# A change to a kernel

A Trainium2 kernel in raw Bass. Each change is traced through the code before it is run; then its result is given, and at the end why.

## The inputs

From the reference program:

~~~python
D_MODEL = 1024
BATCH = 1
SEQ = 2048
DEPTH = 1
DEC_BATCH = 8
DEC_SEQ = 4
PAST_LEN = 16384
PAGE_SIZE = 128
MIX_WIDTH = D_MODEL
N_MIXERS = 4
GROUP_WIDTH = MIX_WIDTH // N_MIXERS
N_SUB = 4
SUB_DIM = GROUP_WIDTH // N_SUB
POOL_WINDOWS = (2, 4, 8, 16)
POOL_BUF = max(POOL_WINDOWS) - 1
CONV_WIDTH = 31
SHORT_WIDTH = 3
CHUNK = 128
D_FF = 4 * D_MODEL
EPS = 1e-6
IN_WIDTH = GROUP_WIDTH * (1 + 2 + 2 + 3)
kernel_name = "hybrid_parallel_pool_conv_sgu_shortconv_step"
_drawn_inputs = setup_inputs
def setup_inputs(seed: int = 0) -> dict:
    key = jax.random.key(seed)
    ks = jax.random.split(key, 24)
    def nrm(k, shape, scale):
        return jax.random.normal(k, shape, jnp.float32) * scale
    return {
        "x_prompt": nrm(ks[0], (BATCH, SEQ, D_MODEL), 1.0),
        "x_sample": nrm(ks[1], (DEC_BATCH, DEC_SEQ, D_MODEL), 1.0),
        "state_pool": nrm(ks[2], (DEPTH, DEC_BATCH, POOL_BUF, GROUP_WIDTH), 1.0),
        "state_conv": nrm(ks[3], (DEPTH, DEC_BATCH, CONV_WIDTH - 1, GROUP_WIDTH), 0.5),
        "state_short": nrm(ks[4], (DEPTH, DEC_BATCH, SHORT_WIDTH - 1, GROUP_WIDTH), 1.0),
        "norm_mix_pre": 1.0 + nrm(ks[5], (DEPTH, D_MODEL), 0.1),
        "norm_mix_post": 1.0 + nrm(ks[6], (DEPTH, D_MODEL), 0.1),
        "norm_ffn_pre": 1.0 + nrm(ks[7], (DEPTH, D_MODEL), 0.1),
        "norm_ffn_post": 1.0 + nrm(ks[8], (DEPTH, D_MODEL), 0.1),
        "w_in": nrm(ks[9], (DEPTH, D_MODEL, IN_WIDTH), D_MODEL ** -0.5),
        "w_out": nrm(ks[10], (DEPTH, MIX_WIDTH, D_MODEL), MIX_WIDTH ** -0.5),
        "w_pool": nrm(ks[11], (DEPTH, N_SUB, SUB_DIM, SUB_DIM), SUB_DIM ** -0.5),
        "pool_scale": 1.0 + nrm(ks[12], (DEPTH, GROUP_WIDTH), 0.1),
        "conv_w": nrm(ks[13], (DEPTH, CONV_WIDTH, GROUP_WIDTH), CONV_WIDTH ** -0.5),
        "conv_b": nrm(ks[14], (DEPTH, GROUP_WIDTH), 0.01),
        "conv_ln_g": 1.0 + nrm(ks[15], (DEPTH, GROUP_WIDTH), 0.1),
        "conv_ln_b": nrm(ks[16], (DEPTH, GROUP_WIDTH), 0.01),
        "sgu_ln_g": 1.0 + nrm(ks[17], (DEPTH, GROUP_WIDTH), 0.1),
        "sgu_ln_b": nrm(ks[18], (DEPTH, GROUP_WIDTH), 0.01),
        "sgu_w": nrm(ks[19], (DEPTH, N_SUB, CHUNK, CHUNK), CHUNK ** -0.5),
        "sgu_b": 1.0 + nrm(ks[20], (DEPTH, N_SUB, CHUNK), 0.1),
        "short_w": nrm(ks[21], (DEPTH, SHORT_WIDTH, GROUP_WIDTH), SHORT_WIDTH ** -0.5),
        "w_ffn_up": nrm(ks[22], (DEPTH, D_MODEL, D_FF), D_MODEL ** -0.5),
        "w_ffn_down": nrm(ks[23], (DEPTH, D_FF, D_MODEL), D_FF ** -0.5),
    }
def setup_inputs(seed=0):
    import zlib
    import numpy as np
    out = dict(_drawn_inputs(seed))
    spreads = {}
    factors = {'conv_b': 8.0, 'conv_ln_b': 8.0, 'sgu_ln_b': 5.711}
    for name, (base, spread) in spreads.items():
        noise = np.random.default_rng([zlib.crc32(name.encode()), seed]).standard_normal(out[name].shape)
        drawn = base * np.exp(spread * noise) if base else spread * noise
        out[name] = __import__('jax').numpy.asarray(drawn.astype(out[name].dtype))
    for name, factor in factors.items():
        out[name] = (out[name] * factor).astype(out[name].dtype)
    return out
~~~

## The kernel

This version passes the check below. Parts that the changes do not touch are left out, as marked.

~~~python
import concourse.bass as bass
from concourse import mybir
from contextlib import ExitStack
def hybrid_trunk_step(nc, x_prompt, x_sample, state_pool, state_conv, state_short, g_mix_pre, g_mix_post,
                      g_ffn_pre, g_ffn_post, w_in, w_out, w_pool, pool_scale, conv_w, conv_b, conv_ln_g,
                      conv_ln_b, sgu_ln_g, sgu_ln_b, sgu_w, sgu_b, short_w, w_up, w_down,
                      y_prompt, y_sample, new_pool_p, new_pool_s, new_conv_p, new_conv_s,
                      new_short_p, new_short_s, chunk_v_s):
    fp32, f32r, bf16 = mybir.dt.float32, mybir.dt.float32r, mybir.dt.bfloat16
    ALU, ACT, AX = mybir.AluOpType, mybir.ActivationFunctionType, mybir.AxisListType
    PE, DVE, SC, GP = nc.tensor, nc.vector, nc.scalar, nc.gpsimd
    P = 128
    D = x_prompt.shape[2]
# ... lines 14 to 16 left out
    K = D // P
    GW = D // 4
    PC = 256
    NP = D // PC
    N1 = 512
    NB = SEQ // N1
    CH = P
    NCH = N1 // CH
# ... lines 25 to 27 left out
    Q = w_up.shape[2] // D
    EPS = 1e-6
    HEAD = 64
# ... lines 31 to 33 left out
    NI = len(COLS)
    order = [("I", b, 0, jj) for b in range(NB) for jj in range(NI)] + [("O", 0, 0, p) for p in range(NP)]
    for b in range(NB):
        for q in range(Q):
            order += [("U", b, q, p) for p in range(NP)]
            if q < Q - 1 or b == NB - 1:
                order += [("D", b, q, p) for p in range(NP)]
            else:
                order += [("D", b, q, 0)] + [("O", b + 1, 0, p) for p in range(NP)]
                order += [("D", b, q, p) for p in range(1, NP)]
    NPAN = len(order)
    J2 = NB * NI
# ... lines 46 to 56 left out
    def token_banks(b):
        pairs = [[(2 * i + h, (2 * i + h) * P, P) for h in range(2)] for i in range(NCH // 2)]
        return pairs if b < NB - 1 else pairs + [[(NCH, N1, NS)]]
    NRING = 6
    bank_of, wrote, freed, turn = {}, [0] * NRING, [0] * NRING, 0
    for j in range(J2, NPAN):
        kind, b, q, p = order[j]
        n_banks = 2 * len(halves(b)) if kind == "U" else len(token_banks(b))
        for i in range(n_banks):
            bank = turn % 4 if j < J2 + NP else (turn - 2 * NP + 4) % NRING
# ... lines 67 to 79 left out
    with ctx:
        def sb(name, shape, dt=fp32, to=ctx):
            return to.enter_context(nc.sbuf_tensor(name, shape, dt))
# ... lines 83 to 87 left out
        x2_d = nc.dram_tensor("x2_scratch", [T, D], fp32, kind="Internal").ap()
# ... lines 89 to 95 left out
        eps = sb("eps", [P, 1])
# ... lines 97 to 106 left out
        junk = sb("junk", [P, D], bf16)
# ... lines 108 to 115 left out
        oms = sb("oms", [P, NCH + 1, NP])
        osum = sb("osum", [P, NCH + 1])
        oroot = sb("oroot", [P, NCH + 1])
        oinv = sb("oinv", [P, NCH + 1])
# ... lines 120 to 122 left out
        yms = sb("yms", [P, NCH + 1, NP])
# ... lines 124 to 138 left out
        x_smp = sb("x_smp", [NS, D], to=p1)
        gpre = sb("gpre", [P, D], to=p1)
# ... lines 141 to 145 left out
        x0 = sb("x0", [P, NCH, D], to=p0)
        p0.close()
        conv = sb("conv", [P, 2, 2, N1], to=p1)
# ... lines 149 to 153 left out
        zs = sb("zs", [NS, 2 * D], to=p1)
# ... lines 155 to 180 left out
        o_sb = sb("o_sb", [P, NCH + 1, D], to=p2)
        mixc = sb("mixc", [P, 2, K, P], to=p2)
        x_in = sb("x_in", [P, 2, D], to=p2)
        g_mix = sb("g_mix", [P, D], to=p2)
        g_up = sb("g_up", [P, D], to=p2)
        g_out = sb("g_out", [P, D], to=p2)
        f_sb = sb("f_sb", [P, 2, D], to=p2)
# ... lines 188 to 190 left out
        f2_sb = sb("f2_sb", [P, NCH + 1, D], to=p2)
# ... lines 192 to 260 left out
        yb_done = sem("yb_done")
# ... lines 262 to 300 left out
        o_sq = sem("o_sq")
        o_sum = sem("o_sum")
        o_root = sem("o_root")
        o_inv = sem("o_inv")
# ... lines 305 to 336 left out
        def source(j):
# ... lines 338 to 342 left out
            if kind == "U":
                return w_up_v[:, :, q * D + p * PC:q * D + (p + 1) * PC]
            return w_dn_v[q][:, :, p * PC:(p + 1) * PC]
        def wait_panel(eng, j):
            if j < 0:
                return
            if j < NI:
                eng.wait_ge(zs_done, j + 1)
            elif j < J2:
                eng.wait_ge(tile_done, 2 * (j + 1))
            else:
                bank, done, _ = bank_of[j, "last"]
                eng.wait_ge(bank_done[bank], done)
        def x_tile(n):
            r = n % NCH
            if n == NCH:
                return v_n[:, :, :].rearrange("p a c -> p (a c)")
            if n < 2 * NCH:
                return x0[:, r, :]
            return raw[:, r // 2, :, :].rearrange("p k c -> p (k c)")[:, (r % 2) * D:(r % 2 + 1) * D]
        def wait_bank(eng, j, i):
            bank, done, _ = bank_of[j, i]
# ... lines 365 to 370 stand in the diff
            tiles = token_banks(b)[g]
            return tiles[0][0], tiles[-1][0] + 1
        def x_rows(b, i, n):
            if i == NCH:
                return x_sample.rearrange("b t c -> (b t) c")
            return x_prompt[0, b * N1 + i * P:b * N1 + i * P + n, :]
        def y_rows(b, i, n):
            if i == NCH:
                return y_sample.rearrange("b t c -> (b t) c")
            return y_prompt[0, b * N1 + i * P:b * N1 + i * P + n, :]
        xin_seq = []
        for b in range(NB):
            xin_seq += [("x", b, i) for i, _, _ in tiles_of(b)]
            if b > 0:
                xin_seq += [("x2", b - 1, i) for i, _, _ in tiles_of(b - 1)]
        xin_no = {key: m for m, key in enumerate(xin_seq)}
        def no(b, i):
            return TB[b] + i
# ... lines 389 to 393 left out
        def _(sp):
# ... lines 395 to 407 left out
            for j, (kind, b, q, p) in enumerate(order):
                s = j % 2
                if j not in part_no:
                    if j in (J2, J2 + 1):
# ... lines 412 to 440 left out
                if j == J2 + 1:
# ... lines 442 to 455 left out
            for i, _, n in tiles_of(NB - 1):
                sp.wait_ge(y_ready, no(NB - 1, i) + 1)
# ... lines 458 to 462 left out
        def _(pool):
            pool.dma_start(gpre[:, :], g_mix_pre[0].partition_broadcast(P)).then_inc(s_gpre, 16)
            GP.memset(ident[:, :], 0.0).then_inc(pool_init, 1)
            GP.memset(eps[:, :], EPS).then_inc(pool_init, 1)
# ... lines 467 to 491 left out
            def store(b, m, done, src):
                pool.wait_ge(done, 2 * b + 2)
                pool.dma_start(mixT_d[:, 2 * m:2 * m + 2, b * N1:(b + 1) * N1], src).then_inc(mix_st[m], 16)
            def mix_in(b, i):
                m = no(b, i)
                _, t0, n = tiles_of(b)[i]
# ... lines 498 to 505 left out
            def rows_in(what, b, i):
                m = xin_no[what, b, i]
                _, t0, n = tiles_of(b)[i]
                if m >= 2:
                    before, b0, i0 = xin_seq[m - 2]
                    pool.wait_ge(x2_ready if before == "x" else y_ready, no(b0, i0) + 1)
                if what == "x":
                    src = x_rows(b, i, n)
                else:
                    pool.wait_ge(x2_out, 16 * (no(b, i) + 1))
                    src = x2_d[b * N1 + t0:b * N1 + t0 + n, :]
                pool.dma_start(x_in[0:n, m % 2, :], src).then_inc(xin_full[m % 2], 16)
            def results(b):
                tiles = tiles_of(b)
                for i in range(2):
                    rows_in("x2", b, i)
                for i, _, n in tiles:
                    pool.wait_ge(y_ready, no(b, i) + 1)
                    pool.dma_start(y_rows(b, i, n), f2_sb[0:n, i, :]).then_inc(y_out, 16)
                    if i + 2 < len(tiles):
# ... lines 526 to 530 left out
            store(0, 0, ya_done, pool_d[:, :, :])
            for j in part_no:
# ... lines 533 to 539 left out
                if p == 0:
                    store(b - 1, 3, yd_done, c_short[:, :, :])
                if p == 4:
                    store(b - 1, 2, yc_done, u_sb[:, :, :])
                if p == 6:
                    store(b - 1, 1, yb_done, conv[:, (b - 1) % 2, :, :])
                if p == 7:
                    store(b, 0, ya_done, pool_d[:, :, :])
            pool.wait_ge(d_step, 8 + 4 * NB)
            pool.wait_ge(short_step, 4 * NB)
            pool.wait_ge(nst_tr, 2)
            for i in range(2):
                mix_in(0, i)
            store(NB - 1, 3, yd_done, c_short[:, :, :])
            pool.wait_ge(mix_st[0], MIX_ST)
            for i in range(2):
                rows_in("x", 0, i)
            pool.wait_ge(smp_tr, 1)
            pool.wait_ge(xs_ready, NCH * NB)
            pool.wait_ge(g_done, 2 * NB)
            for g, dst in ((g_mix_post, g_mix), (g_ffn_pre, g_up), (g_ffn_post, g_out)):
                pool.dma_start(dst[:, :], g[0].partition_broadcast(P)).then_inc(s_gains, 16)
# ... lines 562 to 568 stand in the diff
                        mix_in(b, i)
                    for i in range(2):
                        rows_in("x", b, i)
                for i, t0, n in tiles_of(b):
                    if b < NB - 1:
                        pool.wait_ge(x2_ready, no(b, i) + 1)
                        pool.dma_start(x2_d[b * N1 + t0:b * N1 + t0 + n, :], o_sb[0:n, i, :]).then_inc(x2_out, 16)
                    if i + 2 < len(tiles_of(b)):
                        rows_in("x", b, i + 2)
# ... lines 578 to 583 stand in the diff
        @block.scalar
        def _(act):
            def split_hi(j):
                if j >= NPAN:
                    return
                s = j % 2
                act.wait_ge(raw_full[s], 16 * raw_no[j])
                wait_panel(act, j - 2)
                if 2 <= j < NI:
                    act.wait_ge(parts_out[s], 32 * (j // 2))
                SC.activation(w_hi[:, s, :, :], raw[:, s, :, :], ACT.Copy).then_inc(hi_ready, 1)
            def x_stat(n):
                i = n % NCH
                act.wait_ge(x_full[i], 16 * (n // NCH + 1))
                act.wait_ge(x_sq, n)
                if n == NCH:
                    act.wait_ge(smp_step, 1)
# ... lines 601 to 604 left out
                SC.activation(xroot[:, i:i + 1], xms[:, i:i + 1], ACT.Sqrt, bias=eps[:, :], scale=1.0 / D)\
# ... lines 606 to 618 left out
            def v_square(b):
                act.wait_ge(v_step, 6 * b + 3)
                act.wait_ge(x_tr, 4 * NCH)
                act.wait_ge(yb_done, 2 * b)
                SC.activation(sqcv[:, :, :].rearrange("p a n -> p (a n)"), v_n[:, :, :].rearrange("p a n -> p (a n)"),
                              ACT.Square).then_inc(vsq_ready, 1)
            def v_root(b):
                act.wait_ge(v_step, 6 * b + 4)
                SC.activation(v_small[:, 2, :], v_small[:, 1, :], ACT.Sqrt, bias=eps[:, :], scale=1.0 / HEAD)\
                  .then_inc(vroot_ready, 1)
            def conv_square(b):
                for t in range(2):
                    act.wait_ge(xc_done, 2 * b + t + 1)
                    act.wait_ge(v_step, 6 * b + 4)
                    SC.activation(sqcv[:, t, :], conv[:, b % 2, t, :], ACT.Square).then_inc(sqc_ready, 1)
            def conv_root(b):
                for t in range(2):
                    act.wait_ge(var_ready, 2 * b + t + 1)
                    act.wait_ge(yb_done, 2 * b)
                    SC.activation(inv_c[:, t, :], tr[t][:, :], ACT.Sqrt, bias=eps[:, :]).then_inc(rootc_ready, 1)
            def conv_swish(b):
                for t in range(2):
                    act.wait_ge(cn_step, 4 * b + 3 + t)
                    SC.activation(sqcv[:, t, :], conv[:, b % 2, t, :], ACT.Identity, bias=col("conv_ln_b", t),
                                  scale=col("conv_ln_g", t))
                    SC.activation(inv_c[:, t, :], conv[:, b % 2, t, :], ACT.Sigmoid, bias=col("conv_ln_b", t),
                                  scale=col("conv_ln_g", t)).then_inc(sgm_ready, 1)
            act.dma_start(raw[:, 0, :, :], source(0)).then_inc(raw_full[0], 16)
            act.wait_ge(pool_init, 5)
            SC.activation(warm[:, :], eps[:, :], ACT.Sqrt)
# ... lines 649 to 652 left out
            split_hi(0)
# ... lines 654 to 661 left out
            SC.activation(sms[:, 1:2], sms[:, 0:1], ACT.Sqrt, bias=eps[0:NS, :], scale=1.0 / D).then_inc(smp_step, 1)
            split_hi(1)
# ... lines 664 to 672 left out
            for b in range(NB):
                if b > 0:
# ... lines 675 to 679 left out
                    if b == 2:
                        act.wait_ge(smp_v, 4)
                        SC.activation(vs_small[:, 2, :], vs_small[:, 1, :], ACT.Sqrt, bias=eps[0:NS, :],
                                      scale=1.0 / HEAD).then_inc(smp_vroot, 1)
# ... lines 684 to 686 left out
                if b == 0:
                    zs_part(0)
                    split_hi(2)
# ... lines 690 to 694 left out
                if b == 0:
                    zs_part(1)
                    split_hi(3)
                for t in range(2):
# ... lines 699 to 703 left out
                    SC.activation(conv[:, b % 2, t, :], g_ext[:, t, 0:N1], ACT.Identity, bias=col("conv_b", t),
                                  scale=col("conv_w", t)).then_inc(tap0, 1)
# ... lines 706 to 708 left out
                if b == 0:
                    zs_part(2)
                    split_hi(4)
# ... lines 712 to 721 left out
                if b == 0:
                    zs_part(3)
                    split_hi(5)
# ... lines 725 to 745 left out
                if b == 0:
                    zs_part(4)
                    split_hi(6)
# ... lines 749 to 756 left out
                for t in range(2):
# ... lines 758 to 760 left out
                    SC.activation(c_short[:, t, :], ch_ext[:, t, 0:N1], ACT.Copy, scale=col("short_w", t))\
# ... lines 762 to 765 left out
                if b == 0:
                    zs_part(5)
                    split_hi(7)
                for t in range(2):
                    act.wait_ge(pool_ready, 2 * b + t + 1)
                    SC.activation(pool_d[:, t, :], tr[t][:, :], ACT.Copy, scale=col("pool_scale", t)).then_inc(ya_done, 1)
# ... lines 772 to 782 left out
                if b == NB - 1:
                    split_hi(J2)
# ... lines 785 to 789 left out
                        for i in range(2):
                            h_hi(NCH * (b + 1) + 2 * t + i)
                if b == 0:
                    zs_part(7)
            def mix_part(b, i):
                m = no(b, i)
                _, t0, n = tiles_of(b)[i]
                act.wait_ge(mix_full[m % 2], 16 * (m // 2 + 1))
                if b == 0:
                    act.wait_ge(tile_done, 2 * J2 - 1 + i // 2)
                else:
                    wait_panel(act, index("U", b - 1, Q - 1, NP - 1))
                SC.activation(act_hi[:, :, t0:t0 + n], mixc[:, m % 2, :, 0:n], ACT.Copy).then_inc(mix_hi, 1)
            def o_squares(j, i):
                _, b, _, p = order[j]
                bank, _, free = bank_of[j, i]
                act.wait_ge(bank_free[bank], free + 1)
                for tile, _, n in token_banks(b)[i]:
# ... lines 808 to 817 stand in the diff
                act.wait_ge(x2_ready, m + 1)
                if m > 0:
                    act.wait_ge(x2_sq, m)
                else:
                    act.wait_ge(x_sq, NCH * NB)
                SC.activation(junk[0:n, :], o_sb[0:n, i, :], ACT.Square, accum_out=fms[0:n, i:i + 1]).then_inc(x2_sq, 1)
                act.wait_ge(x2_sq, m + 1)
                SC.activation(froot[0:n, i:i + 1], fms[0:n, i:i + 1], ACT.Sqrt, bias=eps[0:n, :], scale=1.0 / D)\
                  .then_inc(f_root, 1)
            def f_part(b, i):
                m = no(b, i)
                _, t0, n = tiles_of(b)[i]
                for hh in range(2):
                    act.wait_ge(f_tr, 2 * m + hh + 1)
                    SC.activation(act_hi[:, 4 * hh:4 * hh + 4, t0:t0 + n],
                                  tr[hh][:, :].rearrange("p (k t) -> p k t", k=4)[:, :, 0:n], ACT.Copy).then_inc(f_hi, 1)
            def squared_relu(j, i):
                _, b, q, p = order[j]
# ... lines 836 to 848 left out
            def d_copy(j, i):
                _, b, q, p = order[j]
                bank = bank_of[j, i][0]
                tiles = token_banks(b)[i]
                tile, n, nt = tiles[0][0], tiles[0][2], len(tiles)
# ... lines 854 to 861 left out
                SC.activation(f2_sb[0:n, tile:tile + nt, p * PC:(p + 1) * PC],
                              mm[bank][0:n, 0:nt * PC].rearrange("p (h c) -> p h c", h=nt), ACT.Copy)\
                  .then_inc(bank_free[bank], 1)
            def y_squares(j, i):
# ... lines 866 to 868 left out
                for tile, _, n in token_banks(b)[i]:
                    act.wait_ge(y_sq, NP * no(b, 0) + p * len(tiles_of(b)) + tile)
                    SC.activation(junk_y[0:n, :], f2_sb[0:n, tile, p * PC:(p + 1) * PC], ACT.Square,
                                  accum_out=yms[0:n, tile, p:p + 1]).then_inc(y_sq, 1)
            def y_root_of(b, g=0):
                a, e = y_span(b, g)
                act.wait_ge(y_sum, b + g + 1)
                SC.activation(yroot[:, a:e], ysum[:, a:e], ACT.Sqrt, bias=eps[:, :], scale=1.0 / D).then_inc(y_root, 1)
            def u_panel(j):
                _, b, q, p = order[j]
                n = 2 * len(halves(b))
                for i in range(n):
                    if i == n - 1 and p < NP - 1:
                        split_hi(j + 2)
                    squared_relu(j, i)
                if p == NP - 1:
                    split_hi(j + 2)
            def token_panel(j, piece):
                _, b, q, p = order[j]
                n = len(token_banks(b))
                for i in range(n):
                    if i == n - 1:
                        split_hi(j + 2)
                    piece(j, i)
            def d_piece(j, i):
                if order[j][2] == 0:
                    d_copy(j, i)
# ... lines 896 to 908 stand in the diff
                o_root_of(b)
                x2_stat(b, 0)
                x2_stat(b, 1)
                y_squares(j1, 0)
                split_hi(j1 + 2)
                x2_stat(b, 2)
                y_squares(j1, 1)
                f_part(b, 0)
                x2_stat(b, 3)
                y_squares(j1 + 1, 0)
                f_part(b, 1)
                split_hi(j1 + 3)
                y_squares(j1 + 1, 1)
                f_part(b, 2)
                if tail:
                    x2_stat(b, NCH)
                y_squares(j1 + 2, 0)
                f_part(b, 3)
                split_hi(j1 + 4)
                y_squares(j1 + 2, 1)
                if tail:
                    f_part(b, NCH)
            b = NB - 1
            for i in range(NCH):
                mix_part(0, i)
            split_hi(J2 + 1)
            v_square(b)
            v_root(b)
            token_panel(J2, o_squares)
            token_panel(J2 + 1, o_squares)
# ... lines 939 to 947 stand in the diff
                    SC.activation(pool_ds[:, t, :], tr[0][:, t * NS:(t + 1) * NS], ACT.Copy, scale=col("pool_scale", t))\
                      .then_inc(smp_y[0], 1)
            def sample_conv_square():
                for t in range(2):
                    act.wait_ge(smp_xc, t + 1)
                    SC.activation(csq_s[:, t, :], conv_s[:, t, :], ACT.Square).then_inc(smp_sq, 1)
            def sample_conv_root():
                for t in range(2):
                    act.wait_ge(smp_var, 2)
                    SC.activation(cinv_s[:, t, :], tr[1][:, t * NS:(t + 1) * NS], ACT.Sqrt, bias=eps[:, :])\
                      .then_inc(smp_rc, 1)
            def sample_swish():
                for t in range(2):
                    act.wait_ge(smp_cn, 3 + t)
                    SC.activation(csq_s[:, t, :], conv_s[:, t, :], ACT.Identity, bias=col("conv_ln_b", t),
                                  scale=col("conv_ln_g", t))
                    SC.activation(cinv_s[:, t, :], conv_s[:, t, :], ACT.Sigmoid, bias=col("conv_ln_b", t),
                                  scale=col("conv_ln_g", t)).then_inc(smp_sgm, 1)
            for b in range(NB):
                for q in range(Q):
                    for p in range(NP):
# ... lines 969 to 979 left out
                    if q < Q - 1:
                        for p in range(NP):
                            token_panel(index("D", b, q, p), d_piece)
                    elif b == NB - 1:
                        for p in range(NP - 1):
                            token_panel(index("D", b, q, p), d_piece)
# ... lines 986 to 988 left out
                    else:
                        j = index("D", b, q, 0)
                        for i in range(len(tiles_of(b + 1))):
                            mix_part(b + 1, i)
                        token_panel(j, y_squares)
                        for p in range(NP):
                            token_panel(j + 1 + p, o_squares)
                        f_between(b + 1)
        @block.vector
        def _(dve):
            def split_lo(j):
                if j >= NPAN:
                    return
                s = j % 2
                dve.wait_ge(hi_ready, split_no[j])
                if 2 <= j < NI:
                    dve.wait_ge(parts_out[s], 32 * (j // 2))
                DVE.tensor_tensor(w_lo[:, s, :, :], raw[:, s, :, :], w_hi[:, s, :, :].bitcast(fp32), ALU.subtract)\
                   .then_inc(lo_ready, 1)
# ... lines 1008 to 1010 left out
            DVE.memset(oms[:, :, :], 0.0).then_inc(dve_init, 1)
# ... lines 1012 to 1020 left out
            def x_norm(n):
# ... lines 1022 to 1024 left out
                DVE.reciprocal(xinv[:, i:i + 1], xroot[:, i:i + 1]).then_inc(x_inv, 1)
# ... lines 1026 to 1036 left out
            def tap(b, k):
                for t in range(2):
# ... lines 1039 to 1042 left out
                    c = conv[:, b % 2, t, :]
                    DVE.scalar_tensor_tensor(out=c, in0=g_ext[:, t, k:k + N1], scalar=col("conv_w", 2 * k + t), in1=c,
                                             op0=ALU.mult, op1=ALU.add).then_inc(conv_step, 1)
# ... lines 1046 to 1048 left out
            def v_centre(b):
# ... lines 1050 to 1053 left out
                DVE.tensor_reduce(v_small[:, 0, :], src, AX.X, ALU.add).then_inc(v_step, 1)
# ... lines 1055 to 1058 left out
                DVE.tensor_tensor(vv, src, v_small[:, 1, :].unsqueeze(2).to_broadcast([P, 4 * NCH, HEAD]), ALU.add)\
                   .then_inc(v_step, 1)
            def v_sum(b):
                sq = sqcv[:, :, :].rearrange("p a n -> p (a n)").rearrange("p (g d) -> p g d", d=HEAD)
                dve.wait_ge(vsq_ready, b + 1)
                DVE.tensor_reduce(v_small[:, 1, :], sq, AX.X, ALU.add).then_inc(v_step, 1)
            def v_scale(b):
                vv = v_n[:, :, :].rearrange("p a (h d) -> p (a h) d", d=HEAD)
                dve.wait_ge(vroot_ready, b + 1)
                DVE.reciprocal(v_small[:, 0, :], v_small[:, 2, :]).then_inc(v_step, 1)
# ... lines 1069 to 1071 left out
            def centre(b):
                for t in range(2):
                    dve.wait_ge(mean_ready, 2 * b + t + 1)
                    DVE.tensor_tensor(conv[:, b % 2, t, :], conv[:, b % 2, t, :], tr[t][:, :], ALU.subtract)\
                       .then_inc(xc_done, 1)
            def conv_scale(b):
                for t in range(2):
                    dve.wait_ge(rootc_ready, 2 * b + t + 1)
                    DVE.reciprocal(inv_c[:, t, :], inv_c[:, t, :]).then_inc(cn_step, 1)
                for t in range(2):
                    dve.wait_ge(cn_step, 4 * b + t + 1)
                    DVE.tensor_tensor(conv[:, b % 2, t, :], conv[:, b % 2, t, :], inv_c[:, t, :], ALU.mult)\
                       .then_inc(cn_step, 1)
            def conv_out(b):
                for t in range(2):
                    dve.wait_ge(sgm_ready, 2 * b + t + 1)
                    DVE.tensor_tensor(conv[:, b % 2, t, :], sqcv[:, t, :], inv_c[:, t, :], ALU.mult).then_inc(yb_done, 1)
            def gate(b):
                v = "p (c t) -> p c t"
                for t in range(2):
                    dve.wait_ge(sgu_ready, 2 * b + t + 1)
                    DVE.scalar_tensor_tensor(out=s_gate[:, t, :].rearrange(v, c=NCH),
                                             in0=mm[4 + t][:, :].rearrange(v, c=NCH), scalar=col("sgu_ln_g", t),
                                             in1=bias2[:, t, :].unsqueeze(1).to_broadcast([P, NCH, CH]),
                                             op0=ALU.mult, op1=ALU.add).then_inc(s_done, 1)
# ... lines 1097 to 1099 left out
            def windows(b):
# ... lines 1101 to 1105 left out
                for i, (a, out, src, t, lo, sh) in enumerate(plan):
# ... lines 1107 to 1110 left out
                    DVE.tensor_tensor(win[pr, out, lo:L], x[:, lo:L], x[:, lo - sh:L - sh], ALU.add).then_inc(pool_step, 1)
# ... lines 1112 to 1149 left out
            def short(b):
                for k in range(1, STAPS):
                    for t in range(2):
# ... lines 1153 to 1156 left out
                        DVE.scalar_tensor_tensor(out=c_short[:, t, :], in0=ch_ext[:, t, k:k + N1],
                                                 scalar=col("short_w", 2 * k + t), in1=c_short[:, t, :],
                                                 op0=ALU.mult, op1=ALU.add).then_inc(short_step, 1)
# ... lines 1160 to 1169 left out
            def sample_v_centre():
                src = zs[:, COLS[VV]:COLS[VV] + PC].rearrange("p (h d) -> p h d", d=HEAD)
                vv = vs_n[:, :].rearrange("p (h d) -> p h d", d=HEAD)
                DVE.tensor_reduce(vs_small[:, 0, :], src, AX.X, ALU.add).then_inc(smp_v, 1)
# ... lines 1174 to 1176 left out
                DVE.tensor_tensor(vv, src, vs_small[:, 1, :].unsqueeze(2).to_broadcast([NS, 4, HEAD]), ALU.add)\
                   .then_inc(smp_v, 1)
            def sample_v_sum():
                sq = vs_out[:, :].rearrange("p (h d) -> p h d", d=HEAD)
                dve.wait_ge(smp_vsq, 1)
                DVE.tensor_reduce(vs_small[:, 1, :], sq, AX.X, ALU.add).then_inc(smp_v, 1)
            def sample_v_scale():
                vv = vs_n[:, :].rearrange("p (h d) -> p h d", d=HEAD)
                dve.wait_ge(smp_vroot, 1)
                DVE.reciprocal(vs_small[:, 0, :], vs_small[:, 2, :]).then_inc(smp_v, 1)
# ... lines 1187 to 1192 left out
                DVE.tensor_tensor(vs_out[:, :], vs_out[:, :], sgu_bb[0:NS, :], ALU.add).then_inc(vout_done, 1)
# ... lines 1194 to 1197 left out
            split_lo(0)
# ... lines 1199 to 1203 left out
            DVE.reciprocal(sms[:, 2:3], sms[:, 1:2]).then_inc(smp_step, 1)
# ... lines 1205 to 1207 left out
            split_lo(1)
# ... lines 1209 to 1212 left out
            DVE.tensor_tensor(bias2[:, :, :], mm[4][:, 0:2 * P].rearrange("p (t n) -> p t n", t=2), sgu_bias, ALU.add)\
               .then_inc(bias_ready, 1)
            for b in range(NB):
# ... lines 1216 to 1232 left out
                else:
                    split_lo(2)
                    split_lo(3)
# ... lines 1236 to 1242 left out
                else:
                    split_lo(4)
# ... lines 1245 to 1249 left out
                else:
                    split_lo(5)
# ... lines 1252 to 1254 left out
                else:
                    split_lo(6)
                gated(b)
                short(b)
                if b == 0:
                    split_lo(7)
# ... lines 1261 to 1266 left out
                if last:
                    taps(b, range(19, 22))
                    split_lo(J2)
# ... lines 1270 to 1273 left out
                        h_lo(NCH * (b + 1) + i)
                        if i < 3:
                            tap(b, 22 + i)
            def mix_part(b, i):
                m = no(b, i)
                _, t0, n = tiles_of(b)[i]
                dve.wait_ge(mix_hi, m + 1)
                DVE.tensor_tensor(act_lo[:, :, t0:t0 + n], mixc[:, m % 2, :, 0:n],
                                  act_hi[:, :, t0:t0 + n].bitcast(fp32), ALU.subtract).then_inc(mix_lo, 1)
            def o_copy(j, i):
                _, b, _, p = order[j]
                bank = bank_of[j, i][0]
                tiles = token_banks(b)[i]
                tile, n, nt = tiles[0][0], tiles[0][2], len(tiles)
                wait_bank(dve, j, i)
                if b == 0:
                    dve.wait_ge(mix_st[3], MIX_ST)
                else:
# ... lines 1292 to 1304 stand in the diff
                n = tiles_of(b)[i][2]
                o = o_sb[0:n, i, :]
                at = xin_no["x", b, i]
                DVE.scalar_tensor_tensor(out=o, in0=o, scalar=oinv[0:n, i:i + 1], in1=g_mix[0:n, :],
                                         op0=ALU.mult, op1=ALU.mult).then_inc(o_scaled, 1)
                dve.wait_ge(o_scaled, m + 1)
                dve.wait_ge(xin_full[at % 2], 16 * (at // 2 + 1))
                DVE.tensor_tensor(o, o, x_in[0:n, at % 2, :], ALU.add).then_inc(x2_ready, 1)
            def f_tile(b, i):
                m = no(b, i)
                n = tiles_of(b)[i][2]
                dve.wait_ge(f_root, m + 1)
                DVE.reciprocal(finv[0:n, i:i + 1], froot[0:n, i:i + 1]).then_inc(f_inv, 1)
                dve.wait_ge(f_inv, m + 1)
                if m >= 2:
                    dve.wait_ge(f_tr, 2 * (m - 1))
                DVE.scalar_tensor_tensor(out=f_sb[0:n, m % 2, :], in0=o_sb[0:n, i, :], scalar=finv[0:n, i:i + 1],
                                         in1=g_up[0:n, :], op0=ALU.mult, op1=ALU.mult).then_inc(f_ready, 1)
            def f_part(b, i):
                m = no(b, i)
                _, t0, n = tiles_of(b)[i]
                for hh in range(2):
                    dve.wait_ge(f_hi, 2 * m + hh + 1)
                    DVE.tensor_tensor(act_lo[:, 4 * hh:4 * hh + 4, t0:t0 + n],
                                      tr[hh][:, :].rearrange("p (k t) -> p k t", k=4)[:, :, 0:n],
                                      act_hi[:, 4 * hh:4 * hh + 4, t0:t0 + n].bitcast(fp32), ALU.subtract)\
                       .then_inc(f_lo, 1)
# ... lines 1332 to 1344 left out
            def d_add(j, i):
                _, b, q, p = order[j]
                bank = bank_of[j, i][0]
                tiles = token_banks(b)[i]
                tile, n, nt = tiles[0][0], tiles[0][2], len(tiles)
                f2 = f2_sb[0:n, tile:tile + nt, p * PC:(p + 1) * PC]
                if q == 1:
                    before = index("D", b, 0, p)
                else:
                    before = index("D", b, q - 1, p)
# ... lines 1355 to 1357 left out
                DVE.tensor_tensor(f2, mm[bank][0:n, 0:nt * PC].rearrange("p (h c) -> p h c", h=nt), f2, ALU.add)\
                   .then_inc(bank_free[bank], 1)
            def y_inverse(b, g=0):
                a, e = y_span(b, g)
                dve.wait_ge(y_sq, NP * no(b, 0) + (NP - 1) * len(tiles_of(b)) + e)
                DVE.tensor_reduce(ysum[:, a:e], yms[:, a:e, :], AX.X, ALU.add).then_inc(y_sum, 1)
                dve.wait_ge(y_root, b + g + 1)
                DVE.reciprocal(yinv[:, a:e], yroot[:, a:e]).then_inc(y_inv, 1)
                dve.wait_ge(y_inv, b + g + 1)
            def y_tile(b, i):
                m = no(b, i)
                n = tiles_of(b)[i][2]
# ... lines 1370 to 1379 left out
                DVE.tensor_tensor(y, y, x2, ALU.add).then_inc(y_ready, 1)
            def u_panel(j):
                _, b, q, p = order[j]
                n = 2 * len(halves(b))
                for i in range(n):
                    if i == n - 1 and p < NP - 1:
                        split_lo(j + 2)
                    u_parts(j, i)
                if p == NP - 1:
                    split_lo(j + 2)
            def token_panel(j, piece):
                _, b, q, p = order[j]
                n = len(token_banks(b))
                for i in range(n):
                    if i == n - 1:
                        split_lo(j + 2)
                    piece(j, i)
            def d_piece(j, i):
                if order[j][2] > 0:
                    d_add(j, i)
            def last_o_panel(j):
                _, b, q, p = order[j]
                for i in range(len(token_banks(b))):
# ... lines 1403 to 1419 stand in the diff
                j1 = index("D", b - 1, Q - 1, 1)
                tail = len(tiles_of(b)) > NCH
                o_inverse(b)
                x2_tile(b, 0)
                x2_tile(b, 1)
                d_add(j1, 0)
                f_tile(b, 0)
                x2_tile(b, 2)
                split_lo(j1 + 2)
                d_add(j1, 1)
                f_tile(b, 1)
                f_part(b, 0)
                x2_tile(b, 3)
                d_add(j1 + 1, 0)
                f_tile(b, 2)
                f_part(b, 1)
                split_lo(j1 + 3)
                d_add(j1 + 1, 1)
                f_tile(b, 3)
                f_part(b, 2)
# ... lines 1440 to 1442 left out
                f_part(b, 3)
                if tail:
                    f_tile(b, NCH)
                split_lo(j1 + 4)
                d_add(j1 + 2, 1)
                if tail:
                    f_part(b, NCH)
            b = NB - 1
            mix_part(0, 0)
            mix_part(0, 1)
            taps(b, range(28, 30))
            mix_part(0, 2)
            taps(b, range(30, 31))
            mix_part(0, 3)
            split_lo(J2 + 1)
            v_centre(b)
            v_sum(b)
            token_panel(J2, o_copy)
            v_scale(b)
            token_panel(J2 + 1, o_copy)
# ... lines 1463 to 1472 stand in the diff
                L = HP + NT_S
                def view(slot, pr):
                    return win_s[pr, slot, :].rearrange("p (b l) -> p b l", b=NB_S)
                dve.wait_ge(sx_copied, 5)
                dve.wait_ge(st_copied, 5)
                for i, (a, out, src, t, lo, sh) in enumerate(plan):
                    pr = slice(a, P)
                    x = as_ext[pr, t, :, :] if src is None else view(src, pr)
                    if i > 1:
                        dve.wait_ge(smp_win, i)
                    DVE.tensor_tensor(view(out, pr)[:, :, lo:L], x[:, :, lo:L], x[:, :, lo - sh:L - sh], ALU.add)\
                       .then_inc(smp_win, 1)
                dve.wait_ge(smp_win, 6)
                for (a, t, w), slot in zip(WIN, (0, 1, 2, 3)):
                    pr = slice(a, a + HEAD)
                    DVE.scalar_tensor_tensor(out=pool_ds[pr, t, :].rearrange("p (b t) -> p b t", b=NB_S),
                                             in0=view(slot, pr)[:, :, HP:L], scalar=1.0 / w,
# ... lines 1490 to 1493 left out
            def sample_taps(ks):
                for k in ks:
                    for t in range(2):
                        x, c = gs_ext[:, t, :, k:k + NT_S], sample_rows(conv_s, t)
                        if k == 0:
                            DVE.tensor_scalar(c, x, col("conv_w", t), col("conv_b", t), ALU.mult, ALU.add)\
                               .then_inc(smp_conv, 1)
                        else:
                            dve.wait_ge(smp_conv, 2 * (k - 1) + t + 1)
                            DVE.scalar_tensor_tensor(out=c, in0=x, scalar=col("conv_w", 2 * k + t), in1=c,
                                                     op0=ALU.mult, op1=ALU.add).then_inc(smp_conv, 1)
            def sample_short():
                for k in range(STAPS):
                    for t in range(2):
# ... lines 1508 to 1510 left out
                        else:
                            dve.wait_ge(smp_short, 2 * (k - 1) + t + 1)
                            DVE.scalar_tensor_tensor(out=c, in0=x, scalar=col("short_w", 2 * k + t), in1=c,
                                                     op0=ALU.mult, op1=ALU.add).then_inc(smp_short, 1)
# ... lines 1515 to 1517 left out
            def sample_gate():
                for t in range(2):
                    dve.wait_ge(smp_sgu, 2)
                    DVE.scalar_tensor_tensor(out=sample_rows(gate_s, t),
# ... lines 1522 to 1524 left out
                                             op0=ALU.mult, op1=ALU.add).then_inc(smp_s, 1)
# ... lines 1526 to 1533 left out
            def sample_conv_out():
                for t in range(2):
                    dve.wait_ge(smp_rc, t + 1)
                    DVE.reciprocal(cinv_s[:, t, :], cinv_s[:, t, :]).then_inc(smp_cn, 1)
# ... lines 1538 to 1544 left out
            for b in range(NB):
                for q in range(Q):
                    for p in range(NP):
# ... lines 1548 to 1565 left out
                    if q < Q - 1:
                        for p in range(NP):
                            token_panel(index("D", b, q, p), d_piece)
                    elif b == NB - 1:
                        for p in range(NP - 1):
                            token_panel(index("D", b, q, p), d_piece)
# ... lines 1572 to 1576 left out
                    else:
                        j = index("D", b, q, 0)
                        for i in range(len(tiles_of(b + 1))):
                            mix_part(b + 1, i)
                        token_panel(j, d_piece)
                        for p in range(NP - 1):
                            token_panel(j + 1 + p, o_copy)
                        last_o_panel(j + NP)
                        f_between(b + 1)
        @block.tensor
        def _(pe):
# ... lines 1588 to 1641 left out
            def mean_of(b):
                for t in range(2):
# ... lines 1644 to 1649 left out
                    head_stat(tr[t], conv[:, b % 2, t, :], N1, mean_ready)
# ... lines 1651 to 1781 left out
            def transpose_f(b, i):
                m = no(b, i)
                _, t0, n = tiles_of(b)[i]
# ... lines 1785 to 1831 left out
            for j in range(J2, NPAN):
# ... lines 1833 to 1835 left out
                if kind == "U":
                    if q == 0 and p == 0:
                        pe.wait_ge(f_hi, 2 * no(b, len(tiles_of(b))))
                        pe.wait_ge(f_lo, 2 * no(b, len(tiles_of(b))))
# ... lines 1840 to 1849 left out
                else:
                    hi, lo = (act_hi, act_lo) if kind == "O" else (u_hi, u_lo)
                    for i, bank_tiles in enumerate(token_banks(b)):
                        bank = take_bank(j, i)
                        for h, (tile, t0, n) in enumerate(bank_tiles):
                            for k in range(K):
                                if kind == "O" and p == 0 and k == 0:
                                    pe.wait_ge(mix_lo, no(b, tile) + 1)
                                if kind == "D" and p == 0 and i == 0 and h == 0:
# ... lines 1859 to 1863 left out
                            if kind == "D" and q == Q - 1 and b < NB - 1:
# ... lines 1865 to 1874 left out
                if kind == "O" and b == 0:
# ... lines 1876 to 1880 left out
                    if p == NP - 1:
# ... lines 1882 to 1916 left out
~~~

## The check

Each version is built for the chip and then run in the instruction-level simulator with its race detector on. The run must end, and the outputs must be finite and agree with the reference within bounds. A version can fail by a data race, a semaphore race, a deadlock, NaN or inf, wrong values, a read of memory that it has not written, or a refusal by the build. The simulator fills memory that was never written with NaN and refuses most reads of bytes that still belong to an earlier tile. The race detector takes semaphore waits and drains, with what follows from them, as order. Queue order serves between TensorE's matmuls and transposes, except in the row-tile case below; on another engine it does not order a compute instruction's write after an earlier compute instruction's read, whatever the distance. It also counts as data races, when nothing orders them, two engines on one PSUM bank and 32-partition quadrant, reads included; two matmuls from different row tiles of one tiling mode into one bank and quadrant; and two Pool instructions in which different Q7 cores both read or both write the same 16 partitions, the cores being counted from each operand's start partition. A wait on an engine's compute instruction covers its earlier compute instructions. Most reads of SBUF or PSUM bytes last written under another tensor's name are refused, padding included.

## Change 1, to the kernel above

~~~diff
--- before.py
+++ after.py
@@ -365,6 +365,13 @@
             eng.wait_ge(bank_done[bank], done)
         def tiles_of(b):
             return [t for bank in token_banks(b) for t in bank]
+        def o_span(b, g):
+            if b > 0:
+                return 0, len(tiles_of(b))
+            tiles = token_banks(b)[g]
+            return tiles[0][0], tiles[-1][0] + 1
+        def o_no(b, g):
+            return g + 1 if b == 0 else b + 2
         def y_span(b, g):
             if b < NB - 1:
                 return 0, NCH
@@ -562,7 +569,6 @@
             for i in range(2, NCH):
                 mix_in(0, i)
             store(NB - 1, 2, yc_done, u_sb[:, :, :])
-            store(NB - 1, 1, yb_done, conv[:, (NB - 1) % 2, :, :])
             for b in range(NB):
                 if b > 0:
                     for i, _, _ in tiles_of(b):
@@ -578,6 +584,7 @@
                 if b > 0:
                     results(b - 1)
                 else:
+                    store(NB - 1, 1, yb_done, conv[:, (NB - 1) % 2, :, :])
                     for m, src in ((3, short_s), (0, pool_ds), (2, us_sb), (1, conv_s)):
                         pool.wait_ge(smp_y[m], 2)
                         pool.dma_start(mixT_d[:, 2 * m:2 * m + 2, SEQ:T], src[:, :, :]).then_inc(smp_st, 16)
@@ -808,10 +815,10 @@
                     act.wait_ge(o_sq, NP * no(b, 0) + p * len(tiles_of(b)) + tile)
                     SC.activation(junk_o[0:n, :], o_sb[0:n, tile, p * PC:(p + 1) * PC], ACT.Square,
                                   accum_out=oms[0:n, tile, p:p + 1]).then_inc(o_sq, 1)
-            def o_root_of(b):
-                nt = len(tiles_of(b))
-                act.wait_ge(o_sum, b + 1)
-                SC.activation(oroot[:, 0:nt], osum[:, 0:nt], ACT.Sqrt, bias=eps[:, :], scale=1.0 / D).then_inc(o_root, 1)
+            def o_root_of(b, g=0):
+                a, e = o_span(b, g)
+                act.wait_ge(o_sum, o_no(b, g))
+                SC.activation(oroot[:, a:e], osum[:, a:e], ACT.Sqrt, bias=eps[:, :], scale=1.0 / D).then_inc(o_root, 1)
             def x2_stat(b, i):
                 m = no(b, i)
                 n = tiles_of(b)[i][2]
@@ -896,13 +903,20 @@
                 if order[j][2] == Q - 1:
                     y_squares(j, i)
             def f_of_first():
-                o_root_of(0)
-                for i in range(3):
-                    x2_stat(0, i)
+                j = J2 + NP - 1
+                o_squares(j, 0)
+                o_root_of(0, 0)
+                x2_stat(0, 0)
+                x2_stat(0, 1)
+                o_squares(j, 1)
+                o_root_of(0, 1)
                 f_part(0, 0)
+                f_part(0, 1)
+                x2_stat(0, 2)
                 x2_stat(0, 3)
-                for i in range(1, NCH):
-                    f_part(0, i)
+                split_hi(j + 2)
+                f_part(0, 2)
+                f_part(0, 3)
             def f_between(b):
                 j1 = index("D", b - 1, Q - 1, 1)
                 tail = len(tiles_of(b)) > NCH
@@ -939,9 +953,8 @@
             conv_square(b)
             conv_root(b)
             token_panel(J2 + 2, o_squares)
+            f_of_first()
             conv_swish(b)
-            token_panel(J2 + 3, o_squares)
-            f_of_first()
             def sample_pool_out():
                 for t in range(2):
                     act.wait_ge(smp_pool, 2)
@@ -1292,13 +1305,13 @@
                     dve.wait_ge(x2_out, 16 * no(b, 0))
                 DVE.tensor_copy(o_sb[0:n, tile:tile + nt, p * PC:(p + 1) * PC],
                                 mm[bank][0:n, 0:nt * PC].rearrange("p (h c) -> p h c", h=nt)).then_inc(bank_free[bank], 1)
-            def o_inverse(b):
-                nt = len(tiles_of(b))
-                dve.wait_ge(o_sq, NP * no(b, nt))
-                DVE.tensor_reduce(osum[:, 0:nt], oms[:, 0:nt, :], AX.X, ALU.add).then_inc(o_sum, 1)
-                dve.wait_ge(o_root, b + 1)
-                DVE.reciprocal(oinv[:, 0:nt], oroot[:, 0:nt]).then_inc(o_inv, 1)
-                dve.wait_ge(o_inv, b + 1)
+            def o_inverse(b, g=0):
+                a, e = o_span(b, g)
+                dve.wait_ge(o_sq, NP * no(b, 0) + (NP - 1) * len(tiles_of(b)) + e)
+                DVE.tensor_reduce(osum[:, a:e], oms[:, a:e, :], AX.X, ALU.add).then_inc(o_sum, 1)
+                dve.wait_ge(o_root, o_no(b, g))
+                DVE.reciprocal(oinv[:, a:e], oroot[:, a:e]).then_inc(o_inv, 1)
+                dve.wait_ge(o_inv, o_no(b, g))
                 dve.wait_ge(s_gains, 48)
             def x2_tile(b, i):
                 m = no(b, i)
@@ -1403,17 +1416,22 @@
                     o_copy(j, i)
                 split_lo(j + 2)
             def f_of_first():
-                o_inverse(0)
+                j = J2 + NP - 1
+                o_copy(j, 0)
+                o_inverse(0, 0)
                 x2_tile(0, 0)
                 x2_tile(0, 1)
+                o_copy(j, 1)
                 f_tile(0, 0)
+                f_tile(0, 1)
+                o_inverse(0, 1)
                 x2_tile(0, 2)
-                f_tile(0, 1)
                 f_part(0, 0)
                 x2_tile(0, 3)
+                f_part(0, 1)
                 f_tile(0, 2)
-                f_part(0, 1)
                 f_tile(0, 3)
+                split_lo(j + 2)
                 f_part(0, 2)
                 f_part(0, 3)
             def f_between(b):
@@ -1463,10 +1481,9 @@
             centre(b)
             gate(b)
             token_panel(J2 + 2, o_copy)
+            f_of_first()
             conv_scale(b)
             conv_out(b)
-            last_o_panel(J2 + 3)
-            f_of_first()
             def sample_windows():
                 plan = [(0, 0, None, 0, 13, 1), (0, 2, None, 1, 1, 1), (HEAD, 1, 0, None, 15, 2), (0, 3, 2, None, 3, 2),
                         (0, 2, 3, None, 7, 4), (HEAD, 3, 2, None, 15, 8)]
~~~

### Trace

1. The hunks in order.
 - `o_span`, `o_no`: new helpers giving tile ranges and semaphore targets for `o_sum`, `o_root`, `o_inv`.
 - Pool: the last block's `store(NB - 1, 1, yb_done, conv...)` moves from before block 0's x2 stores to after them. It touches `mix_st[1]` and `mixT_d`.
 - Scalar `o_root_of` and Vector `o_inverse` take a group `g`, over slices of `osum`, `oroot`, `oinv`, `oms`.
 - Scalar and Vector `f_of_first` absorb panel J2+3 bank by bank, with `split_hi`/`split_lo(j + 2)` placed late.
 - `conv_swish`, and `conv_scale` with `conv_out`, move behind `f_of_first`.

2. Helper values. For NCH = 4, block 0's banks hold tiles {0,1} and {2,3}, so the spans are (0,2) and (2,4), and `o_no` is 1 and 2. Block 1 gives span (0,4) and `o_no` 3; block 2 gives 4. The last block has NB = 4, five tiles, span (0,5), and `o_no` 5. Increments of `o_sum` are two in block 0 and one per later block, so the totals 1, 2, 3, 4, 5 agree with the targets.

3. The `o_sq` thresholds. `NP * no(b, 0) + (NP - 1) * len(tiles_of(b)) + e` is 12+2 = 14 for group 0 and 16 for group 1. Panels 0 to 2 make 12 increments, and `o_squares(j, 0)` makes 13 and 14. Does the wait 14 cover all partials of tiles 0 and 1? The chained `act.wait_ge(o_sq, ... + tile)` makes the order fixed, so it does. For block 1 the sum is 16+12+4 = 32, the old `NP * no(b, nt)`.

4. Statistics buffers. `osum[:, 0:2]` is written by DVE, read by ACT after `o_sum` 1, and `oroot[:, 0:2]` is read after `o_root` 1. Group 1 uses columns 2:4, disjoint. Can block 1 overwrite any of them early? Its `oms` writes follow ACT's wait on `o_sum` 2, which covers both reductions. Its `osum` write follows DVE's wait on `o_root` 2. Its `oroot` write follows `o_sum` 3, an increment of an instruction later than both reciprocals, whose completion DVE awaited through `o_inv`. The operands stay SBUF fp32 slices, legal as before.

5. `o_sb` hazards. `x2_tile(0, 0)` rewrites all columns of tile 0 in place. The squares of that tile are complete through `o_sq` 14. `o_copy(j, 1)` writes tiles 2 and 3 while ACT reads tiles 0 and 1 in `x2_stat`: different bytes. `x2_tile(0, 2)` follows `o_inverse(0, 1)`, hence `o_sq` 16. Pool's stores read tile i after `x2_ready` i+1.

6. Scratch outputs. If `junk_o` shared bytes with `junk`, would the new interleave race on ACT? `x2_stat(0, 1)` awaits `x2_sq` 2 before its root, so its square is finished before `o_squares(j, 1)`. Before `x2_stat(0, 2)`, `o_root_of(0, 1)` awaits `o_sum` 2, which follows `o_sq` 16. Either layout is ordered.

7. Does the DVE/ACT/Pool/PE weave deadlock?
 - DVE `o_copy(j, 0)` frees bank 2 (turn 6 of `turn % 4`); ACT squares, DVE reduces, ACT roots, DVE inverts.
 - `x2_tile(0, 0)` and `x2_tile(0, 1)` need `xin_full` of the first two rows, issued early by Pool.
 - ACT's `x2_stat` of 0 and 1 yields `f_root` 2. Meanwhile DVE does `o_copy(j, 1)`, which ACT's `o_squares(j, 1)` needs, then `f_tile` 0 and 1, then reduces group 1. ACT's `o_root_of(0, 1)` sits before `f_part(0, 0)`, so `o_root` 2 arrives.
 - `x2_tile(0, 2)` needs row 2, which Pool issues after `x2_ready` 1.
 - DVE `f_part(0, 0)` needs `f_hi`, which needs PE's transpose of f tile 0; `f_ready` 1 has been given. ACT `f_part(0, 1)` can need tile 0's `f_lo`; DVE supplies it without waiting for that part.
 - `x2_tile(0, 3)` needs row 3, loaded after `x2_ready` 2. ACT then makes `x2_stat` 2 and 3, giving `f_root` 3 and 4. DVE `f_tile(0, 2)` waits `f_tr` 2, and `f_tile(0, 3)` waits `f_tr` 4; both are past.
 - `split_hi(j + 2)` precedes ACT's `f_part(0, 2)`, and DVE's `split_lo` precedes its own, so they match.
 The cycle is open everywhere in the printed lines; PE's extra waits before the transposes are left out.

8. Late split of panel J2+5. It needs `wait_panel(j - 2)`, meaning panel J2+3 done, and the raw load. Panel J2+4 was split in `token_panel(J2 + 2, ...)`, so the first U panel has its weights. That panel awaits all `f_hi` and `f_lo` anyway, and J2+5 is split before the last of those.

9. The moved Pool store. It waits `yb_done` 2·NB, now produced after `f_of_first`. Left in its old place it would have stood ahead of `rows_in("x", 0, 2)`, which `f_of_first` needs. At its new place Pool has issued all four rows, so DVE reaches `conv_out`. The block 0 `mix_in` calls preceded this store before the change as well, and block 1's come after it. The `yc_done` store stays ahead, and `gate(b)` still runs before panel J2+2.

10. Conv chain. DVE `conv_scale` needs `rootc_ready`; `conv_root` on ACT stays before `f_of_first`. So `tr` is read before the f transposes write it; the PE line that waits for it is left out. `conv_swish` follows on ACT by `cn_step`, then `conv_out` by `sgm_ready`: a two-engine exchange with nothing between.

11. Overlay. `f_sb` belongs to p2, while `conv` belongs to p1. Does `f_tile(0, 0)` now write bytes of `conv`, `sqcv` or `inv_c` still live? For `conv`, the earlier order had no DVE wait on `mix_st[1]` before `f_tile`, so a shared range would already have raced with the DMA store. The gains and `mixc` were likewise loaded without a wait on `yb_done`. `conv` is allocated after the hidden lines 141 to 145. Where `sqcv` and `inv_c` lie is left out, so their distance from `f_sb` stays unproved. `f2_sb` is first written in the D panels, after `conv_swish` on ACT, with its waits left out.

12. Forecast. No printed line yields a failure: the counts, ranges and cross-engine order all close. The riskiest new access is `f_tile(0, 0)` writing `f_sb` before `conv_out` has read `sqcv` and `inv_c`. It rests on a layout only partly printed. The riskiest new wait is the `yb_done` store, closed by its place after all `rows_in("x", 0, i + 2)`. A pass is expected, with a data race through the overlay as the main alternative.

Verdict before the run: it passes the check (chance of passing: 72 in 100).

### Result

The version passed the check. It also gave the right result on a Trainium2 chip.

## Why change 1 passed

A near version deadlocked:

~~~text
DeadlockException: Deadlock detected!
simulate(): machine quiescent with 19 timeline(s) still parked — deadlock:
  Core 0: DVE waits for PL, PL waits for DVE.
  Core 0: DVE is stuck at I-4489 (TensorTensor, kernel.py:1325): xin_full0 (Sem228) is 16 and must be >= 32. PL 
~~~

From that version to this one:

~~~diff
--- before.py
+++ after.py
@@ -570,5 +570,4 @@
                 mix_in(0, i)
             store(NB - 1, 2, yc_done, u_sb[:, :, :])
-            store(NB - 1, 1, yb_done, conv[:, (NB - 1) % 2, :, :])
             for b in range(NB):
                 if b > 0:
@@ -586,4 +585,5 @@
                     results(b - 1)
                 else:
+                    store(NB - 1, 1, yb_done, conv[:, (NB - 1) % 2, :, :])
                     for m, src in ((3, short_s), (0, pool_ds), (2, us_sb), (1, conv_s)):
                         pool.wait_ge(smp_y[m], 2)
~~~

The easiest place to break is Pool's in-order stream against Vector's. `conv_out(b)` for the last block now stands after `f_of_first()`. So `store(NB - 1, 1, yb_done, ...)`, which waits `yb_done >= 2 * 3 + 2 = 8`, cannot pass until `f_of_first` ends.

Inside it, `x2_tile(0, 2)` has `at = 2` and waits `xin_full[0] >= 16 * (2 // 2 + 1) = 32`. Before the loop Pool issues only rows 0 and 1, one per slot. Row 2 comes from `rows_in("x", b, i + 2)` in the block 0 loop.

The near version kept the store ahead of that loop. Pool waited for `yb_done` and Vector for row 2: the message's "DVE waits for PL, PL waits for DVE", with `xin_full0` at 16 and needing 32 at a `TensorTensor`, the add in `x2_tile`. Pool's own line is cut off; that it stops at the `yb_done` store follows from the printed order and from the two differing hunks, which move that line alone and end the deadlock.

Here the store follows that loop, so rows 2 and 3 are issued on `x2_ready` 1 and 2 alone, and block 1's `mix_in` still comes after it. In the kernel before the change, `conv_out` preceded `f_of_first`, so the early store was safe. The deciding rule comes from the code: a wait in a queue holds back everything issued behind it.

The trace in hindsight. The forecast was right. Step 9 decided it: it named the old store place as standing ahead of `rows_in("x", 0, 2)`, exactly the near version's deadlock. The recounted targets (1, 2, 3, 4, 5; 14 and 16; 32) hold.

Step 11 is false where the gains and `mixc` are "loaded without a wait on `yb_done`": Pool's earlier `store(b - 1, 1, yb_done, ...)` reaches 2·2+2 = 6 for b = 3. Only the final 8 was not awaited.

Steps 7, 10 and 11 lean on left-out lines: PE's transposes, the `tr` wait and the overlay; step 6 holds for either layout of `junk_o`. The pass settles for the simulator that no race on `f_sb`, `sqcv` or `inv_c` appeared; the chip run gave the right result.

To carry over. When a producer is moved later on one engine, find every queue that waits for it and check that nothing issued behind that wait is needed before the producer's new place.
